# A change to a kernel

A Trainium2 kernel in raw Bass for eight cores. Each change is traced through the code before it is run; then its result is given, and at the end why.

## The inputs

From the reference program:

~~~python
D_MODEL = 1024
BATCH = 1
SEQ = 512
DEPTH = 1
GRID_W = 64
CTX_LEN = 256
N_HEADS = 8
QK_NOPE_DIM = 128
ROPE_DIM = 64
V_HEAD_DIM = 128
QK_HEAD_DIM = QK_NOPE_DIM + ROPE_DIM
Q_LORA_RANK = 256
KV_LORA_RANK = 128
ROPE_BASE = 10000.0
ATTN_SCALE = QK_HEAD_DIM ** -0.5
Q_BLOCK = 128
POOL_WINDOWS = (2, 4, 8, 16)
POOL_GROUPS = 4
POOL_WIDTH = D_MODEL
POOL_GROUP_DIM = POOL_WIDTH // POOL_GROUPS
N_BRANCHES = 2
KV_IN = KV_LORA_RANK + ROPE_DIM
Q_OFF = KV_IN
POOL_OFF = Q_OFF + Q_LORA_RANK
GATE_OFF = POOL_OFF + POOL_WIDTH
IN_WIDTH = GATE_OFF + N_BRANCHES * D_MODEL
PEER_HEADS = 8
N_KEYS = 128
N_EXPERTS = N_KEYS * N_KEYS
PEER_QDIM = 256
PEER_HALF = PEER_QDIM // 2
PEER_TOPK = 16
TOKEN_CHUNK = 128
EPS = 1e-6
kernel_name = "hybrid_mla_pool_peer_dit_block"
_drawn_inputs = setup_inputs
def setup_inputs(seed: int = 0) -> dict:
    key = jax.random.key(seed)
    ks = jax.random.split(key, 22)
    f32 = jnp.float32
    def nrm(k, shape, scale):
        return jax.random.normal(k, shape, f32) * scale
    def gain(k, shape):
        return 1.0 + 0.1 * jax.random.normal(k, shape, f32)
    return {
        "x": nrm(ks[0], (BATCH, SEQ, D_MODEL), 1.0),
        "c": nrm(ks[1], (BATCH, D_MODEL), 1.0),
        "ctx": nrm(ks[2], (BATCH, CTX_LEN, D_MODEL), 1.0),
        "c_ctx": nrm(ks[3], (D_MODEL,), 1.0),
        "w_ada": nrm(ks[4], (DEPTH, D_MODEL, 6 * D_MODEL), 0.5 * D_MODEL ** -0.5),
        "b_ada": nrm(ks[5], (DEPTH, 6 * D_MODEL), 0.01),
        "g_mix_pre": gain(ks[6], (DEPTH, D_MODEL)),
        "g_mix_post": gain(ks[7], (DEPTH, D_MODEL)),
        "g_ffn_pre": gain(ks[8], (DEPTH, D_MODEL)),
        "g_ffn_post": gain(ks[9], (DEPTH, D_MODEL)),
        "w_in": nrm(ks[10], (DEPTH, D_MODEL, IN_WIDTH), D_MODEL ** -0.5),
        "g_q_lora": gain(ks[11], (DEPTH, Q_LORA_RANK)),
        "w_uq": nrm(ks[12], (DEPTH, Q_LORA_RANK, N_HEADS * QK_HEAD_DIM), Q_LORA_RANK ** -0.5),
        "g_kv_lora": gain(ks[13], (DEPTH, KV_LORA_RANK)),
        "w_ukv": nrm(ks[14], (DEPTH, KV_LORA_RANK, N_HEADS * (QK_NOPE_DIM + V_HEAD_DIM)), KV_LORA_RANK ** -0.5),
        "w_pool": nrm(ks[15], (DEPTH, POOL_GROUPS, POOL_GROUP_DIM, POOL_GROUP_DIM), POOL_GROUP_DIM ** -0.5),
        "pool_scale": gain(ks[16], (DEPTH, POOL_WIDTH)),
        "w_out": nrm(ks[17], (DEPTH, D_MODEL, D_MODEL), D_MODEL ** -0.5),
        "peer_wq": nrm(ks[18], (DEPTH, D_MODEL, PEER_HEADS * PEER_QDIM), D_MODEL ** -0.5),
        "peer_keys": nrm(ks[19], (DEPTH, 2, N_KEYS, PEER_HALF), PEER_HALF ** -0.5),
        "peer_u": nrm(ks[20], (DEPTH, N_EXPERTS, D_MODEL), D_MODEL ** -0.5),
        "peer_v": nrm(ks[21], (DEPTH, N_EXPERTS, D_MODEL), D_MODEL ** -0.5),
    }
def setup_inputs(seed=0):
    import zlib
    import numpy as np
    out = dict(_drawn_inputs(seed))
    spreads = {}
    factors = {'g_q_lora': 3.154}
    for name, (base, spread) in spreads.items():
        noise = np.random.default_rng([zlib.crc32(name.encode()), seed]).standard_normal(out[name].shape)
        drawn = base * np.exp(spread * noise) if base else spread * noise
        out[name] = __import__('jax').numpy.asarray(drawn.astype(out[name].dtype))
    for name, factor in factors.items():
        out[name] = (out[name] * factor).astype(out[name].dtype)
    return out
~~~

## The kernel

This version passes the check below. Parts that the changes do not touch are left out, as marked.

~~~python
import concourse.bass as bass
from concourse import mybir
from contextlib import ExitStack
F32 = mybir.dt.float32
U32 = mybir.dt.uint32
ALU = mybir.AluOpType
ACT = mybir.ActivationFunctionType
AX = mybir.AxisListType
CORES = 8
P = 128
D = 1024
KC = D // P
T = 512
C = 256
KEYS = T + C
KT = KEYS // P
LT = T // P
OWN = T // CORES
PAD = 8
SPAN = OWN + 2 * PAD
MINE = slice(PAD, PAD + OWN)
H = 8
LAT = 128
ROPE = 64
KV_W = LAT + ROPE
QDIM = 192
SCALE = float(QDIM) ** -0.5
WINDOWS = (2, 4, 8, 16)
PH = 8
HG = PH // 2
NK = 128
TOPK = 16
SLOTS = HG * TOPK
EPS = 1e-6
CHUNK = 2 * D
QUARTER = P // 4
LOWEST = -3.0e38
COLS = {"b_ada": 48, "g_mix_pre": KC, "g_mix_post": KC, "g_ffn_pre": KC, "g_ffn_post": KC,
        "g_q": 2, "g_kv": 1, "eps": 1, "quarter": 2}
COL_AT = {}
_n = 0
for _k, _w in COLS.items():
    COL_AT[_k] = _n
    _n += _w
NCOLS = _n
TABLES = {"rot_cos": LT * ROPE // 2, "rot_sin": LT * ROPE, "rot_q": 3 * ROPE // 2}
TAB_AT = {}
_n = 0
for _k, _w in TABLES.items():
    TAB_AT[_k] = _n
    _n += _w
NTAB = _n
SAME = {"iota": TOPK, "inv_count": len(WINDOWS) * OWN, "inside": SPAN}
SAME_AT = {}
_n = 0
for _k, _w in SAME.items():
    SAME_AT[_k] = _n
    _n += _w
NSAME = _n
NROWS = P + D // 2 + NSAME
_ORDER = ("ada_mix*8 w_lora w_gate*2 uq*2 ada_rows uk w_gate*2 ada_rows w_gate*2 ada_rows w_gate*2 ada_rows "
          "ada_rows w_poolx*2 ada_rows w_poolx*2 ada_rows uv w_pool ada_rows w_out*2 ada_rows w_out*2 ada_rows*3 wq*8 "
          "ada_rows*4")
def _stream():
    seen, stream = {}, []
    for item in _ORDER.split():
        name, _, n = item.partition("*")
        for _ in range(int(n or 1)):
            stream.append((name, seen.get(name, 0), "dve" if name == "ada_rows" else "pe"))
            seen[name] = seen.get(name, 0) + 1
    return stream
STREAM = _stream()
AT = {(n, i): at for at, (n, i, _) in enumerate(STREAM)}
X_BEFORE = [1, 2, 4, 6]
ROUTE_BEFORE = [0, 4, 16, 32]
AT_ONCE = SLOTS - 6
def _use_count(at):
    return sum(1 for _, _, e in STREAM[:at + 1] if e == STREAM[at][2])
class Steps:
    def __init__(self, eng, sem):
        self.eng, self.sem, self.n = eng, sem, 0
    def add(self, ins):
        ins.then_inc(self.sem, 1)
        self.n = self.n + 1
    def sync(self):
        self.eng.wait_ge(self.sem, self.n)
    def link(self, ins):
        self.add(ins)
        self.sync()
def build(nc, a, out):
    ctx = ExitStack()
    with ctx:
        arena_bytes = nc.sbuf_bytes_remaining // 64 * 64
        ctx.enter_context(nc.sbuf_tensor("arena", [P, arena_bytes // 4], F32))
        base = nc.sbuf_base - arena_bytes
        class Region:
            def __init__(self, at):
                self.at = at
            def __call__(self, name, shape, dt=F32):
                n = 4
                for s in shape[1:]:
                    n *= s
                n = (n + 31) // 32 * 32
                assert self.at + n <= arena_bytes, (name, self.at + n, arena_bytes)
                t = nc.alloc_sbuf_tensor_at(name, list(shape), dt, offset=base + self.at)
                self.at += n
                return t
        sb = Region(0)
        ident = sb("ident", [P, P])
        ones = sb("ones", [P, P])
        cols = sb("cols", [P, NCOLS])
        tab = sb("tab", [P, NTAB])
        same = sb("same", [P, NSAME])
        fold = sb("fold", [P, 2 * OWN])
        keys = sb("keys", [P, 2, NK])
        cond = sb("cond", [P, KC, 2])
        silu = sb("silu", [P, KC, QUARTER])
        scale_row = sb("scale_row", [P, D // 2])
        silu_row = sb("silu_row", [P, D])
        modc = sb("modc", [P, KC, 2, 2])
        a_mix = sb("a_mix", [P, KC, 2])
        modf_raw = sb("modf_raw", [P, 4 * KC])
        modf = sb("modf", [P, 4 * KC])
        gcol_mix = sb("gcol_mix", [P, KC])
# ... lines 125 to 150 left out
        EARLY = sb.at
        x_t = sb("x_t", [P, KC, KEYS])
        LATE_END = sb.at
        START = sb.at
        w_kv = sb("w_kv", [P, KC, KV_W])
        w_kva = sb("w_kva", [P, KC, 2, KV_W])
        START_END = sb.at
# ... lines 158 to 184 left out
        RING_AT = sb.at
# ... lines 186 to 238 left out
        RING = (arena_bytes - RING_AT) // (4 * CHUNK)
        ring = [sb(f"ring{b}", [P, CHUNK]) for b in range(RING)]
        ps = ctx.enter_context(nc.psum_tensor("ps", [P, 8, 512], F32))
        def bank(n, w=512):
            return ps[:, n, 0:w]
        def banks2(n, w):
            return ps[:, n:n + 2, :].rearrange("p a b -> p (a b)")[:, 0:w]
        def tiles(n, w=OWN):
            return ps[:, n, 0:KC * w].rearrange("p (k t) -> p k t", t=w)
        def col(name, n=0):
            return cols[:, COL_AT[name] + n:COL_AT[name] + n + 1]
        def colv(name):
            return cols[:, COL_AT[name]:COL_AT[name] + COLS[name]]
        def table(name):
            return tab[:, TAB_AT[name]:TAB_AT[name] + TABLES[name]]
        def alike(name):
            return same[:, SAME_AT[name]:SAME_AT[name] + SAME[name]]
        def chunk(name, i, parts):
            w = a[name].shape[2]
            return ring[AT[name, i] % RING][:, 0:w].rearrange("p (a b) -> p a b", a=parts)
        def sem(name):
            return ctx.enter_context(nc.semaphore(name))
# ... lines 261 to 266 left out
        rows_in = [sem(f"rows_in{b}") for b in range(RING)]
        pe_used, dve_used, v_used = sem("pe_used"), sem("dve_used"), sem("v_used")
        dve_step, act_step, pool_step = sem("dve_step"), sem("act_step"), sem("pool_step")
        ones_ready, silu_ready, silu_row_done = map(
            sem, ("ones_ready", "silu_ready", "silu_row_done"))
        silu_spread, silu_row_ready = sem("silu_spread"), sem("silu_row_ready")
        sq_ready, sq_added, x_std_ready, xn_ready = map(sem, ("sq_ready", "sq_added", "x_std_ready", "xn_ready"))
        x_rs_ready = sem("x_rs_ready")
# ... lines 275 to 310 left out
        NCH = len(STREAM)
        def wait_free(eng, at):
            before = at - RING
            if before < 0:
                return
            if before >= NCH:
                eng.wait_ge(v_used, before - NCH + 1)
            else:
                eng.wait_ge(pe_used if STREAM[before][2] == "pe" else dve_used, _use_count(before))
        def wait_chunk(eng, name, i):
            at = AT[name, i]
            eng.wait_ge(ring_in[at % RING], 16 * (at // RING + 1))
        def wait_used(eng, name, i):
            eng.wait_ge(pe_used, _use_count(AT[name, i]))
        block = ctx.enter_context(nc.Block())
        @block.sync
        def _(sp):
            for at, (name, i, _) in enumerate(STREAM):
                if at == 1:
                    sp.dma_start(w_kv[:, :, :], a["w_kv"]).then_inc(kv_w_in, 16)
                if at in X_BEFORE:
                    b = X_BEFORE.index(at)
                    sp.dma_start(x_t[:, 2 * b:2 * b + 2, :].rearrange("p k t -> p (k t)"), a["x_t"][b]).then_inc(x_in[b], 16)
                wait_free(sp, at)
# ... lines 335 to 395 left out
        def _(act):
            step = Steps(act, act_step)
            f = nc.scalar.activation
            act.dma_start(cond[:, :, :], a["cond"]).then_inc(cond_in, 16)
            act.dma_start(same_rows[0:2, :], a["rows"]).then_inc(rows_loaded, 16)
            act.dma_start(cols[:, :], a["cols"]).then_inc(cols_in, 16)
            act.wait_ge(ones_ready, 1)
# ... lines 403 to 407 left out
            def square(k):
                act.wait_ge(x_in[k // 2], 16)
                if k >= 2:
                    act.wait_ge(sq_added, max(k - 1, 2))
                f(sq_x[k % 2][:, :], x_t[:, k, :], ACT.Square).then_inc(sq_ready, 1)
            def mod_copy(k):
                wait_used(act, "ada_mix", k)
                if k >= 2:
                    act.wait_ge(mod_done, k - 1)
                f(mod_row[k % 2][:, :], bank(5 + k % 2, 2 * P), ACT.Copy).then_inc(mod_rows_ready, 1)
            def modulate(k):
                act.wait_ge(xn_ready, 1)
                act.wait_ge(a_mix_ready, k + 1)
                f(h_own[:, k, :], h_own[:, k, :], ACT.Identity, scale=a_mix[:, k, 0:1],
                  bias=modc[:, k, 0, 0:1]).then_inc(h_ready, 1)
# ... lines 423 to 426 left out
            for k in range(KC):
                mod_copy(k)
                if k == 2:
                    act.dma_start(tab[:, :], a["tab"]).then_inc(table_in, 16)
                    act.dma_start(keys[:, :, :], a["keys"]).then_inc(keys_in, 16)
                if k + 1 in X_BEFORE:
                    b = X_BEFORE.index(k + 1)
                    square(2 * b)
                    square(2 * b + 1)
# ... lines 436 to 441 left out
            for at in (0, QUARTER):
                f(shift_kv[at:at + 1, 0:LAT], ps[at:at + 1, 2, 2 * KV_W:2 * KV_W + LAT], ACT.Copy).then_inc(shift_kv_ready, 1)
                f(shift_kv[at:at + 1, LAT:], ps[at:at + 1, 3, 2 * KV_W:2 * KV_W + ROPE], ACT.Copy).then_inc(shift_kv_ready, 1)
            wait_used(act, "w_lora", 0)
            f(cq_tok[:, :], bank(0, P), ACT.Copy).then_inc(cq_tok_ready, 1)
            act.wait_ge(cq_turned, 1)
            f(cq_sq[:, :, :], bank(1, 2 * OWN).rearrange("p (a t) -> p a t", t=OWN), ACT.Square).then_inc(cq_sq_ready, 1)
            for t in range(KT):
                act.wait_ge(kv_copied, t // 2 + 1)
                step.add(f(prob[0][:, t * LAT:(t + 1) * LAT], kv_sb[:, t, 0:LAT], ACT.Square, accum_out=kv_ss[:, t:t + 1]))
            act.wait_ge(cq_sum_done, 1)
            f(tok_std[:, :], bank(7, OWN), ACT.Sqrt, scale=0.5 / P, bias=col("eps")).then_inc(cq_std_ready, 1)
# ... lines 454 to 456 left out
            f(ckv_t[:, :], banks2(2, KEYS), ACT.Copy).then_inc(ckv_t_ready, 1)
            wait_used(act, "uq", 1)
            f(qn_tok[:, :], bank(0), ACT.Copy).then_inc(qn_tok_ready, 1)
            act.wait_ge(q_heads_turned, 1)
            f(qn[:, :], bank(2), ACT.Copy).then_inc(qn_ready, 1)
            def prob_exp(qt):
                act.wait_ge(max_ready, qt + 1)
                f(prob[qt][:, :], banks2(2 * (qt % 2), KEYS), ACT.Exp, bias=nmax[:, qt:qt + 1],
                  accum_out=rsum[:, qt:qt + 1]).then_inc(exp_ready, 1)
            def pt_copy(qt):
                act.wait_ge(pt_turned, qt + 1)
                f(p_t[:, :, qt * P:(qt + 1) * P], banks2(4, KEYS).rearrange("p (k q) -> p k q", q=P),
                  ACT.Copy).then_inc(pt_even, 1)
# ... lines 470 to 475 left out
            for n in range(2):
                wait_used(act, "w_gate", 4 * n + 3)
                f(gates[:, n, :], bank(6 + n), ACT.Sigmoid).then_inc(gates_ready, 1)
            wait_used(act, "w_poolx", 3)
            f(pool_tok[:, :], bank(6), ACT.Copy).then_inc(pool_tok_ready, 1)
            act.wait_ge(pool_turned, 1)
            f(pooled[:, :, :], tiles(7), ACT.Copy).then_inc(pooled_ready, 1)
            act.wait_ge(mrg_turned, 1)
            f(mrg[:, :, :], tiles(3), ACT.Copy).then_inc(mrg_ready, 1)
            wait_used(act, "w_out", 3)
            f(y_tok[:, :], bank(4), ACT.Copy).then_inc(y_tok_ready, 1)
            act.wait_ge(y_turned, 1)
# ... lines 488 to 494 left out
            def route_copies(hg):
                wait_used(act, "wq", 2 * hg + 1)
                f(q_tok[hg % 2][:, :, :], bank(2 + hg % 2, 2 * P).rearrange("p (a t) -> p a t", t=P),
                  ACT.Copy).then_inc(q_tok_ready, 1)
                act.wait_ge(q_turned, hg + 1)
                f(q_t[hg % 2][:, :, :], bank(4 + hg % 2, 2 * P).rearrange("p (a t) -> p a t", t=P),
                  ACT.Copy).then_inc(q_t_ready, 1)
                act.wait_ge(sc_done, hg + 1)
                f(s_sb[hg][:, :, :], bank(6 + hg % 2, 2 * NK).rearrange("p (a n) -> p a n", n=NK),
                  ACT.Copy).then_inc(sc_copied, 1)
            def gate_e(hg):
                act.wait_ge(logits_ready, hg + 1)
                f(gate[:, hg, :], gate[:, hg, :], ACT.Exp, accum_out=gsum[:, hg:hg + 1]).then_inc(gate_exp, 1)
            route_copies(0)
            act.wait_ge(hf_turned, 1)
            f(hf_tok[:, :], banks2(0, D), ACT.Copy).then_inc(hf_tok_ready, 1)
            route_copies(1)
            route_copies(2)
            route_copies(3)
            for s in range(SLOTS):
                if s in ROUTE_BEFORE:
                    gate_e(ROUTE_BEFORE.index(s))
                act.wait_ge(dot_ready, s + 1)
                f(gel[:, s:s + 1], dot[:, s:s + 1], ACT.Gelu).then_inc(gelu_ready, 1)
                if s == SLOTS - 8:
                    act.wait_ge(final_rows_done, 1)
                    f(x_mid_tok[:, :], bank(4), ACT.Copy).then_inc(final_rows_ready, 1)
                    f(gcol_row[:, :], bank(5), ACT.Copy).then_inc(final_rows_ready, 1)
            f(spare[:, 2:3], col("eps"), ACT.Sqrt)
            act.wait_ge(v_used, SLOTS)
            f(y_sq.rearrange("p k t -> p (k t)"), bank(2), ACT.Square, accum_out=o_ss[:, :]).then_inc(o_sq_ready, 1)
            act.wait_ge(o_sum_done, 1)
            f(o_std[:, :], bank(3, 1), ACT.Sqrt, scale=1.0 / D, bias=col("eps")).then_inc(o_std_ready, 1)
        @block.vector
        def _(dve):
            step = Steps(dve, dve_step)
            v = nc.vector
            bada = colv("b_ada")
            def per_token(t):
                return t.unsqueeze(1).to_broadcast([P, KC, OWN])
            def per_feature(t):
                return t.unsqueeze(2).to_broadcast([P, KC, OWN])
            dve.wait_ge(silu_ready, 1)
            v.tensor_copy(silu_bc[:, :, :], silu[:, :, 0:1].to_broadcast([P, KC, P])).then_inc(silu_spread, 1)
            dve.wait_ge(ident_ready, 1)
            for n in range(2):
                v.tensor_tensor(fold[:, n * OWN:(n + 1) * OWN], ident[:, 0:OWN], ident[:, OWN:2 * OWN],
                                ALU.add).then_inc(fold_ready, 1)
            dve.wait_ge(silu_row_done, 1)
            v.tensor_copy(silu_row[:, :], banks2(2, D)).then_inc(silu_row_ready, 1)
            def add_squares(k):
                dve.wait_ge(sq_ready, k + 1)
                if k == 1:
                    v.tensor_tensor(sq_all[:, :], sq_x[0][:, :], sq_x[1][:, :], ALU.add).then_inc(sq_added, 2)
                else:
                    dve.wait_ge(sq_added, k)
                    v.tensor_tensor(sq_all[:, :], sq_all[:, :], sq_x[k % 2][:, :], ALU.add).then_inc(sq_added, 1)
            dve.wait_ge(cols_in, 16)
            for k in range(KC):
                dve.wait_ge(mod_done, k + 1)
                both = bada[:, 0:2 * KC].rearrange("p (w k) -> p w k", w=2)[:, :, k:k + 1].to_broadcast([P, 2, 2])
                v.tensor_tensor(modc[:, k, :, :], ps[:, 7, 0:4].rearrange("p (w s) -> p w s", w=2),
                                both, ALU.add).then_inc(mod_copied, 1)
                dve.wait_ge(mod_copied, k + 1)
                v.tensor_scalar(a_mix[:, k, :], modc[:, k, 1, :], 1.0, col("g_mix_pre", k),
                                ALU.add, ALU.mult).then_inc(a_mix_ready, 1)
                dve.wait_ge(a_mix_ready, k + 1)
                dve.wait_ge(kv_w_in, 16)
                for s in range(2):
                    v.tensor_scalar(w_kva[:, k, s, :], w_kv[:, k, :], a_mix[:, k, s:s + 1], None,
                                    ALU.mult).then_inc(w_kva_ready, 1)
                if k + 1 in X_BEFORE:
                    b = X_BEFORE.index(k + 1)
                    if b:
                        add_squares(2 * b)
                    add_squares(2 * b + 1)
                if k == KC - 2:
                    dve.wait_ge(x_std_ready, 1)
                    step.link(v.reciprocal(own_rs[:, :], x_std[:, 0:SPAN]))
                    v.tensor_tensor(h_own[:, :, :], x_t[:, :, 0:SPAN], own_rs[:, :].unsqueeze(1).to_broadcast([P, KC, SPAN]),
                                    ALU.mult).then_inc(xn_ready, 1)
            dve.wait_ge(x_std_turned, 1)
            v.reciprocal(x_rs[:, :], ps[:, 1, C:C + KT]).then_inc(x_rs_ready, 1)
            step.link(v.tensor_scalar(gq_scaled[:, :], colv("g_q"), SCALE, None, ALU.mult))
            def mod_rows(i):
                if i == 0:
                    dve.wait_ge(silu_row_ready, 1)
                wait_chunk(dve, "ada_rows", i)
                rows = chunk("ada_rows", i, 2)
                for n in range(2):
                    m = 2 * i + n
                    ins = v.scalar_tensor_tensor(out=rows[:, n, :], in0=rows[:, n, :], scalar=1.0, in1=silu_row[:, :],
                                                 op0=ALU.mult, op1=ALU.mult, accum_out=modf_raw[:, m:m + 1])
                    if n == 0:
                        step.add(ins)
                    else:
                        ins.then_inc(dve_used, 1)
            def mod_vector(n):
                dve.wait_ge(dve_used, 4 * n + 4)
                step.sync()
                at = slice(n * KC, (n + 1) * KC)
                step.link(v.tensor_tensor(modf[:, at], modf_raw[:, at], bada[:, (2 + n) * KC:(3 + n) * KC], ALU.add))
                return modf[:, at]
            dve.wait_ge(x_rs_ready, 1)
            dve.wait_ge(kv_done, 1)
            for n in range(KT // 2):
                v.tensor_tensor(kv_sb[:, 2 * n:2 * n + 2, :], bank(2 + n, 2 * KV_W).rearrange("p (a w) -> p a w", w=KV_W),
                                x_rs[:, 2 * n:2 * n + 2].unsqueeze(2).to_broadcast([P, 2, KV_W]),
                                ALU.mult).then_inc(kv_copied, 1)
            dve.wait_ge(kv_copied, KT // 2)
            dve.wait_ge(table_in, 16)
            cos = table("rot_cos").rearrange("p (t a f) -> p t a f", a=2, f=ROPE // 4)
            sin = table("rot_sin").rearrange("p (t r) -> p t r", r=ROPE)
            def pairs(t):
                return t.rearrange("p t (a h f) -> p t a h f", a=2, h=2)
            for half in range(2):
                step.add(v.tensor_tensor(pairs(rot_a[:, :, :])[:, :, :, half, :],
                                         pairs(kv_sb[:, 0:LT, LAT:])[:, :, :, half, :], cos, ALU.mult))
            for half in range(2):
                step.add(v.tensor_tensor(pairs(rot_b[:, :, :])[:, :, :, half, :],
                                         pairs(kv_sb[:, 0:LT, LAT:])[:, :, :, 1 - half, :],
                                         pairs(sin)[:, :, :, half, :], ALU.mult))
            dve.wait_ge(kv_std_ready, 1)
            step.link(v.reciprocal(kv_rs[:, :], kv_std[:, :]))
            v.tensor_tensor(ckvn[:, :, :], kv_sb[:, :, 0:LAT], kv_rs[:, :].unsqueeze(2).to_broadcast([P, KT, LAT]),
                            ALU.mult).then_inc(ckvn_ready, 1)
            dve.wait_ge(cq_std_ready, 1)
            step.link(v.reciprocal(tok_rs[:, :], tok_std[:, :]))
            for k in range(2):
                v.scalar_tensor_tensor(out=cqn[:, k, :], in0=ps[:, 1, k * OWN:(k + 1) * OWN], scalar=gq_scaled[:, k:k + 1],
                                       in1=tok_rs[:, :], op0=ALU.mult, op1=ALU.mult).then_inc(cqn_ready, 1)
            for twin in range(2):
                v.tensor_tensor(krd[:, 0:LT, twin, :], rot_a[:, :, :], rot_b[:, :, :], ALU.add).then_inc(kr_ready, 1)
                v.tensor_copy(krd[:, LT:, twin, :], kv_sb[:, LT:, LAT:]).then_inc(kr_ready, 1)
            dve.wait_ge(kr_turned, 1)
            v.tensor_copy(kr_t[:, :], banks2(4, KEYS)).then_inc(kr_t_ready, 1)
            mod_rows(0)
            wait_used(dve, "uq", 1)
            raw = bank(1, H // 2 * ROPE).rearrange("p (h r) -> p h r", r=ROPE)
            cos = (table("rot_q")[:, 0:ROPE // 2].rearrange("p (a f) -> p a f", a=2).unsqueeze(1)
                   .to_broadcast([P, H // 2, 2, ROPE // 4]))
            sin = table("rot_q")[:, ROPE // 2:].unsqueeze(1).to_broadcast([P, H // 2, ROPE])
            for half in range(2):
                step.add(v.tensor_tensor(pairs(qr_swap[:, :, :])[:, :, :, half, :], pairs(raw)[:, :, :, 1 - half, :],
                                         pairs(sin)[:, :, :, half, :], ALU.mult))
            for half in range(2):
                step.add(v.tensor_tensor(pairs(qr_tok[:, :, :])[:, :, :, half, :], pairs(raw)[:, :, :, half, :], cos, ALU.mult))
            step.sync()
            v.tensor_tensor(qr_tok[:, :, :], qr_tok[:, :, :], qr_swap[:, :, :], ALU.add).then_inc(qr_tok_ready, 1)
            dve.wait_ge(q_heads_turned, 2)
            v.tensor_copy(qr[:, :, :], bank(3, 2 * P).rearrange("p (a q) -> p a q", q=P)).then_inc(qr_ready, 1)
            wait_used(dve, "uk", 0)
            v.tensor_scalar(q_lat[:, :], bank(0), col("g_kv"), None, ALU.mult).then_inc(q_lat_ready, 1)
            def row_max(qt):
                dve.wait_ge(s_done, qt // 2 + 1)
                v.tensor_reduce(nmax[:, qt:qt + 1], banks2(2 * (qt % 2), KEYS), AX.X, ALU.max,
                                negate=True).then_inc(max_ready, 1)
            def norm_rows(qt):
                dve.wait_ge(exp_ready, qt + 1)
                step.link(v.reciprocal(rinv[:, qt:qt + 1], rsum[:, qt:qt + 1]))
                v.tensor_scalar(prob[qt][:, :], prob[qt][:, :], rinv[:, qt:qt + 1], None, ALU.mult).then_inc(prob_ready, 1)
            def pt_copy(qt):
                dve.wait_ge(pt_turned, qt + 1)
                v.tensor_copy(p_t[:, :, qt * P:(qt + 1) * P],
                              banks2(4, KEYS).rearrange("p (k q) -> p k q", q=P)).then_inc(pt_odd, 1)
            row_max(0)
            row_max(1)
            norm_rows(0)
            norm_rows(1)
            mod_rows(1)
            pt_copy(1)
            row_max(2)
            row_max(3)
            norm_rows(2)
            norm_rows(3)
            mod_rows(2)
            pt_copy(3)
            mod_rows(3)
            dve.wait_ge(o_lat_done, 1)
            v.tensor_scalar(o_lat[:, :], bank(0), col("g_kv"), None, ALU.mult).then_inc(o_lat_ready, 1)
            for i in range(4, 7):
                mod_rows(i)
            gt_m = mod_vector(0)
            step.link(v.tensor_tensor(gcol_mix[:, :], gt_m, colv("g_mix_post"), ALU.mult))
            dve.wait_ge(gates_ready, 2)
            wait_used(dve, "uv", 0)
            step.add(v.tensor_tensor(attn_g[:, :], bank(1), gates[:, 0, :], ALU.mult))
            wait_used(dve, "w_pool", 0)
            dve.wait_ge(gp_ready, 1)
            step.link(v.tensor_tensor(pool_g[:, :], bank(2), gates[:, 1, :], ALU.mult))
            v.tensor_tensor(mrg_tok[:, :], attn_g[:, :], pool_g[:, :], ALU.add).then_inc(mrg_tok_ready, 1)
            mod_rows(7)
            mod_rows(8)
            mod_rows(9)
            dve.wait_ge(y_std_ready, 1)
            step.link(v.reciprocal(tok_rs[:, :], tok_std[:, :]))
            step.link(v.tensor_tensor(y_n[:, :, :], tiles(5), per_token(tok_rs[:, :]), ALU.mult))
            step.link(v.tensor_tensor(y_n[:, :, :], y_n[:, :, :], per_feature(gcol_mix[:, :]), ALU.mult))
            v.tensor_tensor(x_mid[:, :, :], x_own[:, :, :], y_n[:, :, :], ALU.add).then_inc(x_mid_ready, 1)
            dve.wait_ge(xm_sq_ready, 1)
            v.tensor_reduce(xm_part[:, :], y_sq.rearrange("p k t -> p t k"), AX.X, ALU.add).then_inc(xm_part_ready, 1)
            for i in range(10, 12):
                mod_rows(i)
            dve.wait_ge(xm_std_ready, 1)
            step.link(v.reciprocal(tok_rs[:, :], tok_std[:, :]))
            step.link(v.tensor_tensor(y_n[:, :, :], x_mid[:, :, :], per_token(tok_rs[:, :]), ALU.mult))
            sh_f = mod_vector(1)
            sc_f = mod_vector(2)
            step.link(v.scalar_tensor_tensor(out=a_ffn[:, :], in0=sc_f, scalar=1.0, in1=colv("g_ffn_pre"),
                                             op0=ALU.add, op1=ALU.mult))
            step.link(v.tensor_tensor(y_n[:, :, :], y_n[:, :, :], per_feature(a_ffn[:, :]), ALU.mult))
            for twin in range(2):
                v.tensor_tensor(hfd[:, :, twin, :], y_n[:, :, :], per_feature(sh_f), ALU.add).then_inc(hf_ready, 1)
            dve.wait_ge(rows_copied, 1)
            dve.wait_ge(fold_ready, 2)
            def expert_ids(hg, first):
                at = slice(first, first + 8)
                step.add(v.tensor_scalar(pos_half[:, 0, at], pos[:, at], 4, None, ALU.logical_shift_right))
                step.add(v.tensor_scalar(pos_half[:, 1, at], pos[:, at], TOPK - 1, None, ALU.bitwise_and))
                step.sync()
                for p in range(2):
                    step.add(v.tensor_tensor(pick[:, p, at, :], pos_half[:, p, at].unsqueeze(2).to_broadcast([P, 8, TOPK]),
                                             alike("iota").unsqueeze(1).to_broadcast([P, 8, TOPK]), ALU.is_equal))
                step.sync()
                for p in range(2):
                    step.add(v.tensor_tensor(pick[:, p, at, :], pick[:, p, at, :],
# ... lines 721 to 757 left out
            def gate_norm(hg):
                dve.wait_ge(gate_exp, hg + 1)
                step.link(v.reciprocal(grec[:, hg:hg + 1], gsum[:, hg:hg + 1]))
                step.link(v.tensor_scalar(gate[:, hg, :], gate[:, hg, :], grec[:, hg:hg + 1], None, ALU.mult))
            def expert_dot(s):
                dve.wait_ge(rows_in[s % RING], 16 * (s // RING + 1))
                u = ring[(NCH + s) % RING][:, 0:D]
                v.scalar_tensor_tensor(out=u, in0=u, scalar=1.0, in1=hf_tok[:, :], op0=ALU.mult, op1=ALU.mult,
                                       accum_out=dot[:, s:s + 1]).then_inc(dot_ready, 1)
            def expert_weight(s):
                dve.wait_ge(gelu_ready, s + 1)
                if s >= 4:
                    dve.wait_ge(v_used, s - 3)
                v.tensor_scalar(diag[s % 4][:, :], fold[:, 0:OWN], gel[:, s:s + 1], gate[:, s // TOPK, s % TOPK:s % TOPK + 1],
                                ALU.mult, ALU.mult).then_inc(diag_ready, 1)
            for s in range(SLOTS):
                if s in ROUTE_BEFORE:
                    hg = ROUTE_BEFORE.index(s)
                    route(hg)
                    if hg == 0:
                        for i in range(12, 16):
                            mod_rows(i)
                        gt_f = mod_vector(3)
                        v.tensor_tensor(gcol_ffn[:, :], gt_f, colv("g_ffn_post"), ALU.mult).then_inc(gcol_ready, 1)
# ... lines 782 to 803 left out
        def _(pe):
            mm = nc.tensor.matmul
            def products(dst, weights, moving, n=KC):
                for k in range(n):
                    ins = mm(dst, weights(k), moving(k), start=(k == 0), stop=(k == n - 1))
                return ins
            def token_sums(dst, sq):
                return products(dst, lambda k: ones[:, :], lambda k: sq[:, k, :])
            def square_totals():
                pe.wait_ge(sq_added, KC)
                mm(bank(0), ones[:, :], sq_all[:, 0:T], start=True, stop=True)
                mm(bank(1, C), ones[:, :], sq_all[:, T:KEYS], start=True, stop=True).then_inc(x_sum_done, 1)
            def turn_x_std():
                pe.wait_ge(x_std_ready, 1)
                for t in range(KT):
                    ins = mm(ps[:, 1, C + t:C + t + 1], x_std[0:1, t * P:(t + 1) * P], ones[0:1, 0:1], start=True, stop=True)
                ins.then_inc(x_std_turned, 1)
            def mix_mod(k):
                wait_chunk(pe, "ada_mix", k)
                if k >= 2:
                    pe.wait_ge(mod_rows_ready, k - 1)
                w = chunk("ada_mix", k, KC)
                for j in range(KC):
                    q = slice((j % 4) * QUARTER, (j % 4 + 1) * QUARTER)
                    ins = mm(ps[q, 5 + k % 2, 0:2 * P], silu[:, j, :], w[:, j, :], start=(j < 4), stop=(j >= 4),
                             tile_position=(0, q.start))
                ins.then_inc(pe_used, 1)
            def mix_mod_turn(k):
                pe.wait_ge(mod_rows_ready, k + 1)
                if k >= 1:
                    pe.wait_ge(mod_copied, k)
                for n in range(2):
                    ins = mm(ps[:, 7, 2 * n:2 * n + 2], mod_row[k % 2][:, n * P:(n + 1) * P], colv("quarter"),
                             start=True, stop=True)
                ins.then_inc(mod_done, 1)
            def kv_product(k):
                pe.wait_ge(w_kva_ready, 2 * k + 2)
                for t in range(KT):
                    mm(ps[:, 2 + t // 2, (t % 2) * KV_W:(t % 2 + 1) * KV_W], x_t[:, k, t * P:(t + 1) * P],
                       w_kva[:, k, int(t >= LT), :], start=(k == 0 and t % 2 == 0), stop=False, skip_group_check=True)
                for s, at in enumerate((0, QUARTER)):
                    for bank_n, w in ((2, slice(0, LAT)), (3, slice(LAT, KV_W))):
                        ins = mm(ps[at:at + 1, bank_n, 2 * KV_W:2 * KV_W + w.stop - w.start], modc[:, k, 0, s:s + 1],
                                 w_kv[:, k, w], start=False, stop=False, skip_group_check=True, tile_position=(0, at))
                return ins
            def kv_shift():
                pe.wait_ge(shift_kv_ready, 4)
                for t in range(KT):
                    at = 0 if t < LT else QUARTER
                    ins = mm(ps[:, 2 + t // 2, (t % 2) * KV_W:(t % 2 + 1) * KV_W], x_std[at:at + 1, t * P:(t + 1) * P],
                             shift_kv[at:at + 1, :], start=False, stop=True, skip_group_check=True, tile_position=(at, 0))
                return ins
# ... lines 856 to 867 left out
            for k in range(KC):
# ... lines 869 to 873 left out
                if k == 1:
                    pe.wait_ge(silu_row_ready, 1)
                if k >= 1:
                    if k % 2:
# ... lines 878 to 881 left out
            def project(name, i, bank_n, at, tokens):
                wait_chunk(pe, name, i)
                w = chunk(name, i, KC)
                for k in range(KC):
                    for half in range(2):
                        ins = mm(ps[half * OWN:(half + 1) * OWN, bank_n, at:at + P], tokens(k), w[:, k, half * P:(half + 1) * P],
                                 start=(k == 0), stop=(k == KC - 1), tile_position=(0, half * OWN))
                ins.then_inc(pe_used, 1)
            def turn_tiles(dst, src, n):
                for i in range(n):
                    ins = nc.tensor.transpose(dst[:, i * P:(i + 1) * P], src[:, i * P:(i + 1) * P], ident[:, :])
                return ins
            def own(k):
                return h_own[:, k, MINE]
            def pool_tiles(i):
                pe.wait_ge(h_pool_ready, i + 1)
                project("w_poolx", i, 6, i * P, lambda k: h_pool[:, i, k, :])
            def gate_tiles(i):
                project("w_gate", i, 6 + i // 4, (i % 4) * P, own)
            pe.wait_ge(h_ready, KC)
            project("w_lora", 0, 0, 0, own)
            kv_shift().then_inc(kv_done, 1)
            pe.wait_ge(cq_tok_ready, 1)
            pe.wait_ge(x_rs_ready, 1)
            turn_tiles(bank(1, P), cq_tok, 1).then_inc(cq_turned, 1)
            gate_tiles(0)
            pe.wait_ge(cq_sq_ready, 1)
            products(bank(7, OWN), lambda k: ones[:, :], lambda k: cq_sq[:, k, :], 2).then_inc(cq_sum_done, 1)
            gate_tiles(1)
            pe.wait_ge(ckvn_ready, 1)
            for t in range(KT):
                ins = nc.tensor.transpose(banks2(2, KEYS)[:, t * P:(t + 1) * P], ckvn[:, t, :], ident[:, :])
            ins.then_inc(ckv_turned, 1)
            pe.wait_ge(kr_ready, 4)
            for t in range(KT):
                ins = nc.tensor.transpose(banks2(4, KEYS)[:, t * P:(t + 1) * P],
                                          krd[:, t, :, :].rearrange("p a r -> p (a r)"), ident[:, :])
            ins.then_inc(kr_turned, 1)
            pe.wait_ge(cqn_ready, 2)
            wait_chunk(pe, "uq", 0)
            wait_chunk(pe, "uq", 1)
            w_half = H // 2 * QDIM
            for b, ws in ((0, slice(0, H // 2 * P)), (1, slice(H // 2 * P, w_half))):
                for k in range(2):
                    for half in range(2):
                        ins = mm(ps[half * OWN:(half + 1) * OWN, b, 0:ws.stop - ws.start], cqn[:, k, :],
                                 chunk("uq", k, 1)[:, 0, half * w_half + ws.start:half * w_half + ws.stop],
                                 start=(k == 0), stop=(k == 1), tile_position=(0, half * OWN))
                    if b == 1:
                        ins.then_inc(pe_used, 1)
            pe.wait_ge(qn_tok_ready, 1)
            pe.wait_ge(ckv_t_ready, 1)
            turn_tiles(bank(2), qn_tok, 4).then_inc(q_heads_turned, 1)
            pe.wait_ge(qr_tok_ready, 1)
            turn_tiles(bank(3), qr_tok.rearrange("p h r -> p (h r)"), 2).then_inc(q_heads_turned, 1)
            pe.wait_ge(qn_ready, 1)
            wait_chunk(pe, "uk", 0)
            for m in range(H):
                hs = slice(m * OWN, (m + 1) * OWN)
                ins = mm(ps[:, 0, hs], chunk("uk", 0, H)[:, m // 2 + m % 2 * (H // 2), :], qn[:, hs], start=True, stop=True)
            ins.then_inc(pe_used, 1)
            def scores(first):
                both = (first, first + 1)
                if first:
                    pe.wait_ge(exp_ready, first)
                def parts(qt):
                    return [(bank(2 * (qt % 2) + b, ks.stop - ks.start), ks) for b, ks in ((0, slice(0, T)), (1, slice(T, KEYS)))]
                for qt in both:
                    for dst, ks in parts(qt):
                        mm(dst, q_lat[:, qt * P:(qt + 1) * P], ckv_t[:, ks], start=True, stop=False)
                for b in range(2):
                    for qt in both:
                        dst, ks = parts(qt)[b]
                        rot = slice(qt % 2 * ROPE, (qt % 2 + 1) * ROPE)
                        ins = mm(dst, qr[rot, qt // 2, :], kr_t[rot, ks], start=False, stop=True, tile_position=(rot.start, 0))
                ins.then_inc(s_done, 1)
            def turn(qt):
                pe.wait_ge(prob_ready, qt + 1)
                if qt >= 1:
                    pe.wait_ge(pt_odd if qt % 2 == 0 else pt_even, (qt + 1) // 2)
                for t in range(KT):
                    ins = nc.tensor.transpose(banks2(4, KEYS)[:, t * P:(t + 1) * P], prob[qt][:, t * P:(t + 1) * P], ident[:, :])
                ins.then_inc(pt_turned, 1)
            pe.wait_ge(q_lat_ready, 1)
            pe.wait_ge(qr_ready, 1)
            pe.wait_ge(ckv_t_ready, 1)
            pe.wait_ge(kr_t_ready, 1)
            scores(0)
            gate_tiles(2)
            gate_tiles(3)
            turn(0)
            scores(2)
            turn(1)
            gate_tiles(4)
            turn(2)
            gate_tiles(5)
            turn(3)
            gate_tiles(6)
            gate_tiles(7)
            pe.wait_ge(pt_even, 2)
            pe.wait_ge(pt_odd, 2)
            products(bank(0), lambda t: ckvn[:, t, :], lambda t: p_t[:, t, :], KT).then_inc(o_lat_done, 1)
            pe.wait_ge(gates_ready, 1)
            for i in range(4):
                pool_tiles(i)
            pe.wait_ge(gates_ready, 2)
            pe.wait_ge(pool_tok_ready, 1)
            turn_tiles(bank(7), pool_tok, 4).then_inc(pool_turned, 1)
            pe.wait_ge(o_lat_ready, 1)
            wait_chunk(pe, "uv", 0)
            for h in range(H):
                half, m = h % 2, 2 * (h % (H // 2)) + h // (H // 2)
                ins = mm(ps[half * OWN:(half + 1) * OWN, 1, (h // 2) * P:(h // 2 + 1) * P], o_lat[:, m * OWN:(m + 1) * OWN],
                         chunk("uv", 0, H)[:, h, :], start=True, stop=True, tile_position=(0, half * OWN))
            ins.then_inc(pe_used, 1)
            pe.wait_ge(pooled_ready, 1)
            wait_chunk(pe, "w_pool", 0)
            w = chunk("w_pool", 0, 2 * len(WINDOWS))
            for g in range(len(WINDOWS)):
                for k in range(2):
                    for half in range(2):
                        ins = mm(ps[half * OWN:(half + 1) * OWN, 2, g * P:(g + 1) * P], pooled[:, 2 * g + k, :],
                                 w[:, 2 * g + k, half * P:(half + 1) * P], start=(k == 0), stop=(k == 1),
                                 tile_position=(0, half * OWN))
            ins.then_inc(pe_used, 1)
            pe.wait_ge(mrg_tok_ready, 1)
            turn_tiles(bank(3), mrg_tok, 4).then_inc(mrg_turned, 1)
            pe.wait_ge(mrg_ready, 1)
            for i in range(4):
                project("w_out", i, 4, i * P, lambda k: mrg[:, k, :])
            pe.wait_ge(y_tok_ready, 1)
            turn_tiles(bank(5), y_tok, 4).then_inc(y_turned, 1)
            pe.wait_ge(y_sq_ready, 1)
# ... lines 1015 to 1019 left out
            for hg in range(HG):
                if hg >= 2:
                    pe.wait_ge(q_tok_ready, hg - 1)
                for p in range(2):
                    project("wq", 2 * hg + p, 2 + hg % 2, p * P, lambda k: hfd[:, k, 0, :])
                pe.wait_ge(q_tok_ready, hg + 1)
                if hg >= 2:
# ... lines 1027 to 1040 left out
            for s in range(SLOTS):
                pe.wait_ge(diag_ready, s + 1)
                if s == SLOTS - 1:
                    pe.wait_ge(v_last_in, 16)
                rows = ring[(NCH + s) % RING][:, D:2 * D]
                for half in range(2):
                    ins = mm(ps[half * OWN:(half + 1) * OWN, 2, :], diag[s % 4][:, :], rows[:, half * D // 2:(half + 1) * D // 2],
                             start=(s == 0), stop=(s == SLOTS - 1), tile_position=(0, half * OWN))
                ins.then_inc(v_used, 1)
# ... lines 1050 to 1061 left out
def _order(core):
    import numpy as np
    lo, hi = core * OWN - PAD, (core + 1) * OWN + PAD
    span = [t % T for t in range(lo, hi)]
    rest = [t for t in range(T) if t not in set(span)]
    inside = np.array([0 <= t < T for t in range(lo, hi)], np.float32)
    return np.array(span + rest), inside
def _tables(core):
# ... lines 1070 to 1080 left out
    tabs = {
        "rot_cos": cos.reshape(LT, P, ROPE // 2).transpose(1, 0, 2).reshape(P, -1),
        "rot_sin": sin.reshape(LT, P, ROPE).transpose(1, 0, 2).reshape(P, -1),
        "rot_q": np.tile(np.concatenate([cos[MINE], sin[MINE]], axis=1), (2, 1)),
# ... lines 1085 to 1088 left out
def _layout(x, c, ctx, c_ctx, w_ada, b_ada, g_mix_pre, g_mix_post, g_ffn_pre, g_ffn_post, w_in, g_q_lora, w_uq,
            g_kv_lora, w_ukv, w_pool, pool_scale, w_out, peer_wq, peer_keys, peer_u, peer_v):
    import numpy as np
    def chunks(w):
        n = w.shape[1] // 256
        return w.reshape(KC, P, n, 256).transpose(2, 1, 0, 3).reshape(n, P, KC * 256)
    def vec(t):
        return t.reshape(-1, P).T
    win = w_in[0]
    q_off, pool_off, gate_off = KV_W, KV_W + 256, KV_W + 256 + D
    uq = w_uq[0].reshape(2, P, 2, H // 2, QDIM)
    uq = np.concatenate([uq[..., :P].reshape(2, P, 2, -1), uq[..., P:].reshape(2, P, 2, -1)], axis=-1)
    ukv = w_ukv[0].reshape(LAT, H, 2 * P)
    cols = np.concatenate([vec(b_ada[0]), vec(g_mix_pre[0]), vec(g_mix_post[0]), vec(g_ffn_pre[0]), vec(g_ffn_post[0]),
# ... lines 1103 to 1105 left out
    shared = {
# ... lines 1107 to 1109 left out
        "w_kv": win[:, 0:KV_W].reshape(KC, P, KV_W).transpose(1, 0, 2),
        "ada_mix": w_ada[0][:, 0:2 * D].reshape(KC, P, 2, KC, P).transpose(3, 1, 0, 2, 4).reshape(KC, P, CHUNK),
        "ada_rows": w_ada[0][:, 2 * D:].T.reshape(16, 2, P, D).transpose(0, 2, 1, 3).reshape(16, P, CHUNK),
        "w_lora": chunks(win[:, q_off:pool_off]),
        "w_poolx": chunks(win[:, pool_off:gate_off]),
        "w_gate": chunks(win[:, gate_off:]),
        "uq": uq.reshape(2, P, H * QDIM),
        "uk": ukv[:, :, 0:P].transpose(2, 1, 0).reshape(1, P, H * LAT),
        "uv": ukv[:, :, P:].reshape(1, P, H * P),
        "w_pool": w_pool[0].reshape(4, 2, P, 2 * P).transpose(2, 0, 1, 3).reshape(1, P, CHUNK),
        "w_out": chunks(w_out[0]),
        "wq": chunks(peer_wq[0].reshape(D, 2, HG, 2, P).transpose(0, 2, 3, 1, 4).reshape(D, -1)),
        "experts": np.concatenate([peer_u[0], peer_v[0]], axis=1),
    }
# ... lines 1124 to 1127 left out
    for core in range(CORES):
# ... lines 1129 to 1131 left out
        own.append({"x_t": np.ascontiguousarray(tokens.reshape(KEYS, 4, 2, P).transpose(1, 3, 2, 0).reshape(4, P, 2 * KEYS)),
                    "tab": tab,
                    "rows": np.concatenate([halves, scale, np.stack([alike, np.zeros_like(alike)])], axis=1)})
    return shared, own
def kernel(**inputs):
# ... lines 1137 to 1144 left out
    for name, w in maps[0].items():
        aps[name[3:]] = nc.dram_tensor(name, w.shape, _mybir.dt.from_np(w.dtype), kind="ExternalInput").ap()
    out = nc.dram_tensor("out_0", (P, D // 2), _mybir.dt.float32, kind="ExternalOutput").ap()
# ... lines 1148 to 1152 left out
~~~

## The check

Each version is built for the chip and then run in the instruction-level simulator with its race detector on. The run must end, and the outputs must be finite and agree with the reference within bounds. A version can fail by a data race, a semaphore race, a deadlock, NaN or inf, wrong values, a read of memory that it has not written, or a refusal by the build. The simulator fills memory that was never written with NaN and refuses most reads of bytes that still belong to an earlier tile.

## Change 1, to the kernel above

~~~diff
--- before.py
+++ after.py
@@ -58,8 +58,8 @@
     _n += _w
 NSAME = _n
 NROWS = P + D // 2 + NSAME
-_ORDER = ("ada_mix*8 w_lora w_gate*2 uq*2 ada_rows uk w_gate*2 ada_rows w_gate*2 ada_rows w_gate*2 ada_rows "
-          "ada_rows w_poolx*2 ada_rows w_poolx*2 ada_rows uv w_pool ada_rows w_out*2 ada_rows w_out*2 ada_rows*3 wq*8 "
+_ORDER = ("ada_mix*6 ada_rows ada_mix*2 ada_rows*2 w_lora ada_rows w_gate*2 uq*2 uk w_gate*2 ada_rows w_gate*2 ada_rows "
+          "w_gate*2 ada_rows w_poolx*4 uv w_pool ada_rows w_out*2 ada_rows w_out*2 ada_rows*3 wq*8 "
           "ada_rows*4")
 def _stream():
     seen, stream = {}, []
@@ -71,7 +71,7 @@
     return stream
 STREAM = _stream()
 AT = {(n, i): at for at, (n, i, _) in enumerate(STREAM)}
-X_BEFORE = [1, 2, 4, 6]
+X_BEFORE = [1, 2, 4, 5]
 ROUTE_BEFORE = [0, 4, 16, 32]
 AT_ONCE = SLOTS - 6
 def _use_count(at):
@@ -549,6 +549,19 @@
                 else:
                     dve.wait_ge(sq_added, k)
                     v.tensor_tensor(sq_all[:, :], sq_all[:, :], sq_x[k % 2][:, :], ALU.add).then_inc(sq_added, 1)
+            def mod_rows(i):
+                if i == 0:
+                    dve.wait_ge(silu_row_ready, 1)
+                wait_chunk(dve, "ada_rows", i)
+                rows = chunk("ada_rows", i, 2)
+                for n in range(2):
+                    m = 2 * i + n
+                    ins = v.scalar_tensor_tensor(out=rows[:, n, :], in0=rows[:, n, :], scalar=1.0, in1=silu_row[:, :],
+                                                 op0=ALU.mult, op1=ALU.mult, accum_out=modf_raw[:, m:m + 1])
+                    if n == 0:
+                        step.add(ins)
+                    else:
+                        ins.then_inc(dve_used, 1)
             dve.wait_ge(cols_in, 16)
             for k in range(KC):
                 dve.wait_ge(mod_done, k + 1)
@@ -573,22 +586,12 @@
                     step.link(v.reciprocal(own_rs[:, :], x_std[:, 0:SPAN]))
                     v.tensor_tensor(h_own[:, :, :], x_t[:, :, 0:SPAN], own_rs[:, :].unsqueeze(1).to_broadcast([P, KC, SPAN]),
                                     ALU.mult).then_inc(xn_ready, 1)
+                if k >= KC - 3:
+                    mod_rows(k - KC + 3)
             dve.wait_ge(x_std_turned, 1)
             v.reciprocal(x_rs[:, :], ps[:, 1, C:C + KT]).then_inc(x_rs_ready, 1)
             step.link(v.tensor_scalar(gq_scaled[:, :], colv("g_q"), SCALE, None, ALU.mult))
-            def mod_rows(i):
-                if i == 0:
-                    dve.wait_ge(silu_row_ready, 1)
-                wait_chunk(dve, "ada_rows", i)
-                rows = chunk("ada_rows", i, 2)
-                for n in range(2):
-                    m = 2 * i + n
-                    ins = v.scalar_tensor_tensor(out=rows[:, n, :], in0=rows[:, n, :], scalar=1.0, in1=silu_row[:, :],
-                                                 op0=ALU.mult, op1=ALU.mult, accum_out=modf_raw[:, m:m + 1])
-                    if n == 0:
-                        step.add(ins)
-                    else:
-                        ins.then_inc(dve_used, 1)
+            mod_rows(3)
             def mod_vector(n):
                 dve.wait_ge(dve_used, 4 * n + 4)
                 step.sync()
@@ -628,7 +631,6 @@
                 v.tensor_copy(krd[:, LT:, twin, :], kv_sb[:, LT:, LAT:]).then_inc(kr_ready, 1)
             dve.wait_ge(kr_turned, 1)
             v.tensor_copy(kr_t[:, :], banks2(4, KEYS)).then_inc(kr_t_ready, 1)
-            mod_rows(0)
             wait_used(dve, "uq", 1)
             raw = bank(1, H // 2 * ROPE).rearrange("p (h r) -> p h r", r=ROPE)
             cos = (table("rot_q")[:, 0:ROPE // 2].rearrange("p (a f) -> p a f", a=2).unsqueeze(1)
@@ -661,19 +663,17 @@
             row_max(1)
             norm_rows(0)
             norm_rows(1)
-            mod_rows(1)
+            mod_rows(4)
             pt_copy(1)
             row_max(2)
             row_max(3)
             norm_rows(2)
             norm_rows(3)
-            mod_rows(2)
+            mod_rows(5)
             pt_copy(3)
-            mod_rows(3)
+            mod_rows(6)
             dve.wait_ge(o_lat_done, 1)
             v.tensor_scalar(o_lat[:, :], bank(0), col("g_kv"), None, ALU.mult).then_inc(o_lat_ready, 1)
-            for i in range(4, 7):
-                mod_rows(i)
             gt_m = mod_vector(0)
             step.link(v.tensor_tensor(gcol_mix[:, :], gt_m, colv("g_mix_post"), ALU.mult))
             dve.wait_ge(gates_ready, 2)
@@ -933,6 +933,7 @@
             pe.wait_ge(ckv_t_ready, 1)
             turn_tiles(bank(2), qn_tok, 4).then_inc(q_heads_turned, 1)
             pe.wait_ge(qr_tok_ready, 1)
+            gate_tiles(2)
             turn_tiles(bank(3), qr_tok.rearrange("p h r -> p (h r)"), 2).then_inc(q_heads_turned, 1)
             pe.wait_ge(qn_ready, 1)
             wait_chunk(pe, "uk", 0)
@@ -967,7 +968,6 @@
             pe.wait_ge(ckv_t_ready, 1)
             pe.wait_ge(kr_t_ready, 1)
             scores(0)
-            gate_tiles(2)
             gate_tiles(3)
             turn(0)
             scores(2)
~~~

### Trace

1. The diff, in order.
 - `_ORDER`: the ring stream is rearranged. This touches the `AT` indices, ring slots, and the counts returned by `_use_count` for `pe_used` and `dve_used`.
 - `X_BEFORE`: the last entry goes from 6 to 5. This touches the `x_t` loads, the squares on ACT and the adds on DVE (`x_in`, `sq_ready`, `sq_added`).
 - DVE: `mod_rows` is defined earlier, and rows 0, 1, 2 run at k = 5, 6, 7 of the modulation loop. Row 3 runs after `gq_scaled`.
 - DVE: `mod_rows(0)` before the `uq` rotation is removed. Rows 4, 5, 6 take the places of 1, 2, 3, and the loop over 4 to 6 is removed.
 - PE: `gate_tiles(2)` moves from after `scores(0)` to between the waits and transposes of `qr_tok`. This touches bank 6 columns 256 to 383, `pe_used` and the `w_gate` chunk 2.

2. Stream positions by hand: ada_mix 0-5 at 0-5, ada_rows0 at 6, ada_mix 6, 7 at 7, 8, ada_rows 1, 2 at 9, 10, w_lora 11, ada_rows3 12, w_gate 0, 1 at 13, 14, uq at 15, 16, uk 17, w_gate 2, 3 at 18, 19, ada_rows4 20, w_gate 4, 5 at 21, 22, ada_rows5 23, w_gate 6, 7 at 24, 25, ada_rows6 26, w_poolx 27-30, uv 31, w_pool 32, ada_rows7 33, w_out 0, 1 at 34, 35, ada_rows8 36, w_out 2, 3 at 37, 38, ada_rows 9-11 at 39-41, wq 42-49, ada_rows 12-15 at 50-53. The total is 54, and the old order also sums to 54. There are 16 ada_rows, as `mod_rows(0)` to `mod_rows(15)` need.

3. Does `X_BEFORE = [1, 2, 4, 5]` break the square handshake? ACT runs squares at k = 0, 1, 3, 4. `add_squares(k)` leaves `sq_added` at k + 1. At k = 4 ACT issues `square(6)`, waiting for `sq_added` 5, and `square(7)`, waiting for 6, which `add_squares(5)` supplies in DVE's k = 3 trip. Each wait covers the last reader of `sq_x[k % 2]`. SP loads `x_t` pair 3 before chunk 5, and `act.wait_ge(x_in[k // 2], 16)` guards it. The printed part closes. The PE and ACT lines around `square_totals` are left out and are not judged.

4. Can the earlier `mod_rows` starve the ring? At k = 5 DVE waits for chunk 6, at k = 6 for 9, at k = 7 for 10. Chunk 9 needs position 9 - RING freed. `mix_mod` reaches ada_mix 7 while DVE stands in trip 6, since `mod_rows_ready` for it needs only ACT copies, which wait for `mod_done` k - 1. The value of RING is not printed, but any ring of several slots frees a position consumed already. Row 3 at chunk 12 follows w_lora at 11. w_lora needs `h_ready`, whose inputs `xn_ready` and `a_mix_ready` come before that point. No cycle shows.

5. Is the DVE release count still in order? DVE uses rows 0, 1, 2, 3, 4, 5, 6, 7 in stream order, each adding one to `dve_used`. `mod_vector(0)` waits for 4, reached by rows 0 to 3, and `step.sync()` covers the n = 0 halves. Row 0 still has `dve.wait_ge(silu_row_ready, 1)`. `modf_raw` columns 0 to 7 are therefore written before the read.

6. Does PE still use its chunks in stream order? `_use_count` gives ada_mix 1-8, w_lora 9, w_gate0 10, w_gate1 11, uq0 12, uq1 13, uk 14, w_gate2 15, w_gate3 16. The PE code now runs: uq loop (12, 13), `turn_tiles(bank(2), ...)`, `gate_tiles(2)`, `turn_tiles(bank(3), ...)`, then the uk products with `ins.then_inc(pe_used, 1)`. The actual counts are gate 2 at 14 and uk at 15. The stream still has `uq*2 uk w_gate*2`, so the two are swapped.

7. Who waits for uk? DVE has `wait_used(dve, "uk", 0)`, that is `pe_used >= 14`, followed by `v.tensor_scalar(q_lat[:, :], bank(0), col("g_kv"), ...)`. The value 14 is now supplied by `gate_tiles(2)`, whose last matmul precedes all uk products. Does another wait order DVE after uk? Before it stand `dve.wait_ge(q_heads_turned, 2)` and the copy `qr` from bank 3. `q_heads_turned` reaches 2 at the bank 3 transposes, also before uk. PE then waits for `qn_ready` and chunk uk, and writes `ps[:, 0, hs]` for m = 0 to 7.
 Nothing in DVE's path waits for these eight matmuls. The DVE read of bank 0 and the PE writes to bank 0 are unordered, over all partitions. PE's own path has no wait for this DVE read before uk either: `q_lat_ready` is waited on only afterwards.

8. Could that instead be a deadlock or a benign overlap? DVE proceeds as soon as 14 is there, so nothing blocks. The two touch the same bank and quadrants. The Trainium skill's PSUM page states that two engines on one bank and quadrant at once collide, and that the hardware does not arbitrate. If DVE goes first, it takes the earlier `qn_tok` content of bank 0 as `q_lat`, which would also give wrong values.

9. Is the ring affected too? The slot of position 17 is refilled at 17 + RING after `wait_free` asks for `_use_count(17)` = 14. That is met before uk's matmuls have read the chunk, so the refill is no longer ordered after the uk reads by this wait. SP may be held by later chunks, but not by uk itself. Position 18 asks for 15, met after uk, which is merely late.

10. Other effects of the move. `wait_chunk(pe, "w_gate", 2)` needs position 18 loaded, so 18 - RING freed; positions 0 to 16 are all consumed without uk, so two or more slots suffice. Bank 6 columns 256 to 383 are clear of other open groups, and ACT reads bank 6 after `wait_used(act, "w_gate", 3)` = 16, which follows uk's 15 and gate 3's 16. That reader remains correct. `wait_used(act, "uq", 1)` = 13 is also unchanged.

11. Later DVE rows: row 4 at chunk 20 waits behind `norm_rows(1)`, row 5 at 23 behind `norm_rows(3)`, row 6 at 26 behind `pt_copy(3)`. PE's `turn(3)` needs `pt_odd` 1 from `pt_copy(1)` and then `pt_even`. With a ring of several slots the refills depend only on chunks PE and DVE reach by then. No further fault is found.

12. Weighing: the count swap between uk and gate 2 leaves the read of `bank(0)` for `q_lat` unordered with the uk matmuls on every schedule, and the race detector should meet it in the attention section. The ring-slot hazard is secondary, and wrong `q_lat` values would be the consequence if the run went on. The forecast is a data race on PSUM bank 0.

Verdict before the run: it fails with a data race (chance of passing: 3 in 100).

### Result

The version failed with a data race.

~~~text
RaceCondition: Single-core race (core 0)
WRITE(ring6_174) without proper synchronization with prior op READ(ring6_174) which is PE instruction #278, but this WRITE is only synchronized with PE instructions through #275. The current op is SDMA packets on HWDGE queue of SP (qSPDynamicHW) engines 0,1,2,3,4,5,6,7,8,9,10,11,12,13,14,15 (#33 on engine 0).
Prior Instruction I-2084 :  PE Matmult wait:S[ring_in6]>=32 out=[dt.float32@ps_set:[[4096, 128], [1, 64]]] in=[dt.float32@qn_123_set:[[512, 128], [1, 64]], dt.float32@ring6_174_set:[[2048, 128], [1, 128]]] start_tensor_calc=True stop_tensor_calc=True tile_size=(128, 128) tile_position=(0, 0) 
Current Instruction I-233 :  SP DMACopy wait:S[pe_used]>=14 out=[dt.float32@ring6_174_set:[[2048, 128], [1, 2048]]] in=[dt.float32@in_w_poolx_set+262144:[[2048, 128], [1, 2048]]] queue=qSPDynamicHW mode=Copy oob_is_err=True cce_op=AluOpType.bypass single_packet=False ant_dge_precooked=True  update:S[ring_in6]+=16
~~~

## Trying a fix

Step 9 found this fault. `ring6_174` is the slot of position 17, `uk`; the SP write refills it with `w_poolx` chunk 1 at position 28 after `pe_used` 14, which step 6's swap lets `gate_tiles(2)` supply. The stream must list `w_gate` 2 before `uk`.

~~~diff
--- before.py
+++ after.py
@@ -59,5 +59,5 @@
 NSAME = _n
 NROWS = P + D // 2 + NSAME
-_ORDER = ("ada_mix*6 ada_rows ada_mix*2 ada_rows*2 w_lora ada_rows w_gate*2 uq*2 uk w_gate*2 ada_rows w_gate*2 ada_rows "
+_ORDER = ("ada_mix*6 ada_rows ada_mix*2 ada_rows*2 w_lora ada_rows w_gate*2 uq*2 w_gate uk w_gate ada_rows w_gate*2 ada_rows "
           "w_gate*2 ada_rows w_poolx*4 uv w_pool ada_rows w_out*2 ada_rows w_out*2 ada_rows*3 wq*8 "
           "ada_rows*4")
~~~

Gate 2 now counts 14, `uk` 15 and gate 3 16, the order in which PE runs them. That closes both the refill race and the early read of bank 0 for `q_lat`. Positions from 19 on keep their places and the total stays 54. With 11 slots, gate 2 at position 17 needs only `ada_rows` 0 freed, so no cycle shows. The left-out lines, and later phases that the first stop hid, remain the risk. Chance of passing: 90 in 100.

The patched version passed the check.

The run confirms in the simulator that the new stream order ends the race; it was not run on a chip. The patch cures the fault and keeps the change; `uk` merely loads one place later. "must list `w_gate` 2 before `uk`" is too strong: calling `gate_tiles(2)` after the uk products would also match the counts. "needs only `ada_rows` 0 freed" omits that SP issues in order and first waits for positions 0 to 5.

## Why change 1 failed

`_use_count` turns a stream position into a `pe_used` count, so PE must consume its chunks in stream order. The rule comes from the code. Before the change `gate_tiles(2)` followed `scores(0)`, and so the uk products. A chip would be exposed too: weights may be overwritten during use, and DVE may read bank 0 before or during the uk writes. The chip effect is not run.

The trace in hindsight. Step 6 decided it, with the swap of gate 2 and uk. Step 9 named the refill of uk's slot that the message reports, without the RING value of 11.

Step 12 is wrong in rank: "The ring-slot hazard is secondary". The message reports the ring6 refill, not PSUM bank 0.

Step 11 is false in "`turn(3)` needs `pt_odd` 1 from `pt_copy(1)`". `turn(3)` waits for `pt_even` 2, and `pt_odd` 1 is the wait of `turn(2)`.

The bank 0 race of steps 7 and 8 follows from the code but was never reported, since the run stopped at the refill. The patched version does not have it, as uk's count is 15 there. Its pass supports steps 3, 4 and 10 in the simulator only.

To carry over. When a consumer call moves in a kernel whose waits derive counts from a stream list, recount the actual increments against that list. Check every wait on a swapped entry, the slot refill as well as the result's reader.
